# A change to a kernel

A Trainium2 kernel in Tile. Each change is traced through the code before it is run; then its result is given, and at the end why.

## The inputs

From the reference program:

~~~python
D_MODEL = 1024
BATCH = 1
SEQ = 256
DEPTH = 2
CHUNK = 64
CONV_CH = 512
CONV_WIDTH = 3
GLA_HEADS = 4
GLA_DK = 64
GLA_DV = 128
GLA_KW = GLA_HEADS * GLA_DK
GLA_VW = GLA_HEADS * GLA_DV
GATE_RANK = 16
GATE_NORMALIZER = 16.0
GATE_LOG_MIN = -1.0
MIX_WIDTH = CONV_CH + GLA_VW
IN_WIDTH = 3 * CONV_CH + 2 * GLA_KW + 2 * GLA_VW + GATE_RANK
IN_SPLITS = (
    CONV_CH,
    2 * CONV_CH,
    3 * CONV_CH,
    3 * CONV_CH + GLA_KW,
    3 * CONV_CH + 2 * GLA_KW,
    3 * CONV_CH + 2 * GLA_KW + GLA_VW,
    3 * CONV_CH + 2 * GLA_KW + 2 * GLA_VW,
)
D_FF = 2816
N_EXPERTS = 8
TOP_K = 2
D_FF_EXPERT = 2816
N_DENSE = (DEPTH + 1) // 2
N_MOE = DEPTH // 2
DEEPNORM_ALPHA = (2.0 * DEPTH) ** 0.25
DEEPNORM_BETA = (8.0 * DEPTH) ** -0.25
LN_EPS = 1e-5
RMS_EPS = 1e-6
N_A = DEPTH // 2
N_B = DEPTH - N_A
PLE_DIM = 256
FOX_HEADS = 16
FOX_HEAD_DIM = D_MODEL // FOX_HEADS
FOX_IN = 3 * D_MODEL + FOX_HEADS
FOX_GATE_BIAS = 3.0
MLA_HEADS = 16
QK_NOPE_DIM = 128
BLOCK_Q = 128
def setup_inputs(seed=0):
    out = dict(first_inputs(seed))
    for name, value in second_inputs(seed + 1).items():
        if name != "x":
            out[name + "_2"] = value
    return out
def setup_inputs(seed=0):
    import zlib
    import numpy as np
    out = dict(_drawn_inputs(seed))
    spreads = {}
    factors = {'gk_b': 8.0,
     'gla_norm_w': 5.828,
     'ple_b_gate_2': 8.0,
     'fox_b_f_2': 44.576,
     'mla_q_norm_2': 8.0,
     'kv_norm_2': 8.0}
    for name, (base, spread) in spreads.items():
        noise = np.random.default_rng([zlib.crc32(name.encode()), seed]).standard_normal(out[name].shape)
        drawn = base * np.exp(spread * noise) if base else spread * noise
        out[name] = __import__('jax').numpy.asarray(drawn.astype(out[name].dtype))
    for name, factor in factors.items():
        out[name] = (out[name] * factor).astype(out[name].dtype)
    return out
~~~

## The kernel

This version passes the check below. Parts that the changes do not touch are left out, as marked.

~~~python
from collections import deque
from contextlib import ExitStack
import concourse.bass as bass
import concourse.tile as tile
from concourse import mybir
from concourse.masks import make_identity
from concourse._compat import with_exitstack
F32 = mybir.dt.float32
F32R = mybir.dt.float32r
BF16 = mybir.dt.bfloat16
AF = mybir.ActivationFunctionType
ALU = mybir.AluOpType
AX = mybir.AxisListType
PSUM = bass.MemoryType.PSUM
P = 128
D = 1024
S = 256
KB = D // P
DFF = 2816
CW = 256
# ... lines 21 to 65 left out
        self.kern, self.src, self.sizes, self.extra, self.halves, self.raw = kern, src, sizes, extra, [], None
# ... lines 67 to 75 left out
    def __init__(self, kern, t, ps, cols, grow=None, mode="T", r=None):
        self.k, self.t, self.ps, self.cols, self.grow, self.mode = kern, t, ps, cols, grow, mode
# ... lines 78 to 138 left out
class Kern:
# ... lines 140 to 145 left out
        self.rawp = pool("rawp", 4)
        self.wp = pool("wp", 1)
        self.rowp = pool("rowp", 1)
        self.lnp = pool("lnp", 2)
        self.smp = pool("smp", 4)
        self.acp = pool("acp", 2)
        self.pacc = pool("pacc", 4, space=PSUM)
        self.pgu = pool("pgu", 2, space=PSUM)
# ... lines 154 to 166 left out
        self.rate, self.sched, self.at, self.ph = 1, "", 0, ''
        self.mod, self.pend, self.mp, self.known, self.memo = {}, deque(), None, set(), {}
        self.queue, self.ready, self.cur, self.live, self.parts = deque(), deque(), None, 0, 0
    def open_pool(self, name):
        self.mstack = ExitStack()
        self.mp = self.mstack.enter_context(self.tc.tile_pool(name=name, bufs=1))
    def close_pool(self):
        self.mstack.close()
        self.mp = None
    def raw(self, src, f=2048):
        t = self.rawp.tile([P, 2048], F32, tag="raw", name="raw")
# ... lines 178 to 182 left out
        self.sched, self.at, self.ph = TICKS.get(name, ""), 0, name
# ... lines 184 to 256 left out
    def mm3(self, out, xh, xl, yh, yl, first, last):
        mm = self.nc.tensor.matmul
        mm(out, xh, yh, start=first, stop=False)
        mm(out, xh, yl, start=False, stop=False)
        mm(out, xl, yh, start=False, stop=last)
    def split(self, h, l, src):
        self.nc.scalar.copy(h, src)
        self.nc.vector.tensor_tensor(out=l, in0=src, in1=h.bitcast(F32), op=ALU.subtract)
# ... lines 265 to 276 left out
    def to_T(self, t, cols, between=None):
        nc = self.nc
        ts = slice(t * P, t * P + P)
        pts = []
        for hf in range(2):
            pt = self.ptr.tile([P, 512], F32, tag="tr", name="pt")
# ... lines 283 to 286 left out
        for hf in range(2):
            ks = slice(hf * 4, hf * 4 + 4)
# ... lines 289 to 302 left out
    def ada_task(self, layer, vec, q):
        nc = self.nc
        def f():
# ... lines 306 to 309 left out
            def half(i):
                wk = w[:, i * D:(i + 1) * D]
                nc.vector.scalar_tensor_tensor(out=wk, in0=wk, scalar=1.0, in1=self.cond, op0=ALU.mult, op1=ALU.mult,
                                               accum_out=out[:, i:i + 1])
            half(0)
            def rest():
# ... lines 316 to 321 left out
            return rest
# ... lines 323 to 326 left out
    def row_of(self, g, tag):
        nc = self.nc
        row = self.rowp.tile([P, D], F32, tag=tag, name=tag)
        for hf in range(2):
            pt = self.ptr.tile([P, 512], F32, tag="tr", name="pt")
            for i in range(4):
                kb = hf * 4 + i
                nc.tensor.matmul(pt[:, i * P:(i + 1) * P], g[:, kb:kb + 1].to_broadcast([P, P]), self.ident,
                                 start=True, stop=True)
            nc.scalar.copy(row[:, hf * 512:hf * 512 + 512], pt)
# ... lines 337 to 342 left out
    def fold(self, gi, sc, sh, name):
        nc = self.nc
        g, b = self.cols[:, gi:gi + 8], self.cols[:, gi + 8:gi + 16]
        if sc is None:
# ... lines 347 to 353 left out
    def gate_up(self, lh, ll, wg, scale, free, mid=None):
        nc = self.nc
        ps = self.pgu.tile([P, 512], F32, tag="gu", name="gu")
        for kb in range(KB):
# ... lines 358 to 360 left out
            self.mm3(ps, lh(kb), ll(kb), wh[:, sl], wl[:, sl], kb == 0, kb == KB - 1)
# ... lines 362 to 367 left out
        sg = self.acp.tile([P, CW], F32, name="sg")
        nc.scalar.activation(out=sg, in_=ps[:, :CW], func=AF.Silu)
        h = self.acp.tile([P, S + 2], F32, tag="h", name="h")[:, :CW]
        nc.vector.scalar_tensor_tensor(out=h, in0=sg, scalar=scale, in1=ps[:, CW:], op0=ALU.mult, op1=ALU.mult)
        self.tick(self.rate)
        return h
    def gate_up_T(self, wg, i, scale, pool, free, mid=None):
        nc = self.nc
        ps = self.pgu.tile([P, 512], F32, tag="gu", name="gu")
        for kb in range(KB):
            u, hf = wg[kb // 4], (kb % 4) // 2
            wh, wl = u.halves[hf]
            for g in range(2):
                o = (kb % 2) * 512 + g * CW + i * P
                self.mm3(ps[:, g * S:(g + 1) * S], wh[:, o:o + P], wl[:, o:o + P], self.uh[:, kb, :], self.ul[:, kb, :],
# ... lines 383 to 389 left out
        sg = self.acp.tile([P, CW], F32, name="sg")
        nc.scalar.activation(out=sg, in_=ps[:, :S], func=AF.Silu)
        h = self.acp.tile([P, S + 2], F32, tag="h", name="h")[:, :S]
        nc.vector.scalar_tensor_tensor(out=h, in0=sg, scalar=scale, in1=ps[:, S:], op0=ALU.mult, op1=ALU.mult)
        self.tick(2)
        hh = pool.tile([P, S], F32R, name="fh", bufs=6)
        hl = pool.tile([P, S], F32R, name="fl", bufs=6)
        self.split(hh, hl, h)
        return hh, hl
    def turn(self, h):
# ... lines 400 to 402 left out
        hh = self.acp.tile([P, CW], F32R, name="hh")
        hl = self.acp.tile([P, CW], F32R, name="hl")
        self.split(hh, hl, tr[:, :CW])
        return hh, hl
    def down(self, part, wd, acc, first, last, free, norm=None, mid=None, then=None):
# ... lines 408 to 410 left out
        for i, hf in order:
            wh, wl = wd.halves[i]
            hh, hl = part(i)
            sl = slice(hf * 512, hf * 512 + 512)
            self.mm3(acc[hf], hh, hl, wh[:, sl], wl[:, sl], first and i == 0, last and i == 1)
# ... lines 416 to 496 left out
    def proj_tok(self, ps, t, units, kbs=range(KB), free=False, mid=None, width=512):
        ts = slice(t * P, t * P + P)
        for kb in kbs:
# ... lines 500 to 502 left out
            self.mm3(ps[:, :width], self.uh[:, kb, ts], self.ul[:, kb, ts], wh[:, sl], wl[:, sl], kb == 0,
# ... lines 504 to 510 left out
    def proj_T(self, ps, unit, off, m, stride=256, free=False):
        n = KB // len(unit.halves)
        for kb in range(KB):
            wh, wl = unit.halves[kb // n]
            sl = slice((kb % n) * stride + off, (kb % n) * stride + off + m)
            self.mm3(ps, wh[:, sl], wl[:, sl], self.uh[:, kb, :], self.ul[:, kb, :], kb == 0, kb == KB - 1)
# ... lines 517 to 520 left out
    def out_proj(self, units, y, acc, kbs, first, last, free, mid=None, ticks=8):
        for n, kb in enumerate(kbs):
            u, half = units[kb // 2], kb % 2
            for hf in range(2):
# ... lines 525 to 528 left out
                else:
                    (yh, yl), (wh, wl) = y(kb), u.halves[half]
                    self.mm3(acc[hf], yh, yl, wh[:, sl], wl[:, sl], *ends)
# ... lines 532 to 564 left out
    def gla_mixer(self, layer, done, start=None, before_out=None):
        nc, a = self.nc, self.a
        k = {}
        def consts():
# ... lines 569 to 578 left out
            gk2 = k["gk2"] = self.acp.tile([16, S], F32, tag="hh", name="gk2")
            nc.sync.dma_start(out=gk2, in_=a["gk_w2"][layer])
        def evac(t, n, ps):
            if n not in k:
                k[n] = self.lnp.tile([P, 2, 512], F32, tag="r", name="vg")
            if n == 0:
                nc.scalar.copy(k[0][:, t, :], ps)
                return
            sg = k[1]
            nc.scalar.activation(out=sg[:, t, :], in_=ps, func=AF.Silu)
        if start is not None:
# ... lines 590 to 618 left out
                    ps = self.pgu.tile([P, 512], F32, tag="gu", name="gu")
                    self.proj_tok(ps, t, un[2 * n:2 * n + 2], free=t == 1, mid=mid)
                    evac(t, n, ps)
        v, sg = k[0], k[1]
        mp = self.mp
        self.rows(ROW_LN1 + 2 * layer)
        ps = self.pgu.tile([P, 512], F32, tag="gu", name="gu")
        self.proj_T(ps[:16, :S], self.take(), 0, 16, stride=16, free=True)
        glow = self.acp.tile([16, S], F32, tag="hl", name="glow")
        nc.scalar.copy(glow, ps[:16, :S])
# ... lines 629 to 632 left out
        for pr in range(2):
# ... lines 634 to 648 left out
        for pr in range(2):
# ... lines 650 to 660 left out
        for pr in range(2):
# ... lines 662 to 670 left out
        else:
            yh = mp.tile([P, 4, S], F32R, name="yh")
            yl = mp.tile([P, 4, S], F32R, name="yl")
        st, yg = {}, {}
        parts = [lambda: self.gla_turn(kout, st), lambda: self.gla_states(v, e1, st)]
        for t in range(2):
            parts.append(lambda t=t: self.gla_scores(t, q, kin, k["mask"], yg))
            for o in range(2):
                parts.append(lambda t=t, o=o: self.gla_out(t, o, q, v, sg, st, yg))
# ... lines 680 to 682 left out
        for i in range(4):
            for m in range(3):
# ... lines 685 to 687 left out
                ps = self.pgu.tile([P, 512], F32, tag="gu", name="gu")
                self.proj_T(ps[:, :S], u, (n % 2) * P, P, free=n % 2 == 1)
                if m == 0:
                    cc = self.acp.tile([P, S], F32, tag="sg", name="cc")
                    nc.scalar.copy(cc, ps[:, :S])
                elif m == 1:
                    z = self.acp.tile([P, S + 2], F32, tag="h", name="z")
# ... lines 695 to 697 left out
                    zz = self.acp.tile([P, S + 2], F32, tag="h", name="zz")[:, :S]
# ... lines 699 to 703 left out
                else:
                    out = yf[:, i, :] if layer in WHOLE else zz
                    nc.vector.tensor_tensor(out=out, in0=ps[:, :S], in1=zz, op=ALU.mult)
                    if layer not in WHOLE:
                        self.split(yh[:, i, :], yl[:, i, :], zz)
# ... lines 709 to 714 left out
        for t in range(2):
            ts = slice(t * P, t * P + P)
            pt = self.ptr.tile([P, 512], F32, tag="tr", name="pt")
            for h in range(4):
                nc.tensor.transpose(pt[:, h * P:(h + 1) * P], yg[t][:, h * P:(h + 1) * P], self.ident)
            gw = self.cols[:, COL_GNW + layer:COL_GNW + layer + 1]
            yo = pt.rearrange("p (h i) -> p h i", h=4)
# ... lines 722 to 729 left out
        def y(t):
# ... lines 731 to 733 left out
            return lambda kb: ((yh[:, kb, ts], yl[:, kb, ts]) if kb < 4
# ... lines 735 to 771 left out
    def gla_turn(self, kout, st):
        nc = self.nc
        kt = st["kt"] = self.mp.tile([P, 2, 2, P], F32, tag="e2", name="kt")
        for t in range(2):
            pt = self.ptr.tile([P, 512], F32, tag="tr", name="pt")
            for pr in range(2):
                nc.tensor.transpose(pt[:, pr * P:(pr + 1) * P], kout[:, pr, t * P:(t + 1) * P], self.ident)
            nc.scalar.copy(kt[:, t].rearrange("p r d -> p (r d)"), pt[:, :S])
    def gla_states(self, v, eb, st):
        nc, kt = self.nc, st["kt"]
        st["st"] = s = self.mp.tile([P, 3, 2, P], F32, name="state")
        for n in range(3):
            t, o = n // 2, (n % 2) * 64
            pk = self.ptr.tile([P, 512], F32, tag="tr", name="pk")
            for pr in range(2):
                for hh in range(2):
                    h = pr * 2 + hh
                    nc.tensor.matmul(pk[hh * 64:hh * 64 + 64, pr * P:(pr + 1) * P],
                                     kt[o:o + 64, t, pr, hh * 64:hh * 64 + 64],
# ... lines 791 to 799 left out
    def gla_scores(self, t, q, kin, mask, yg):
        nc = self.nc
        ts = slice(t * P, t * P + P)
        yg[t] = self.mp.tile([P, 512], F32, tag=("bc", "e1")[t], name="y")
        scs = yg["s", t] = self.mp.tile([P, 2, 2, P], F32, tag="e3", name="scs")
        for o in (0, 1):
            os = slice(o * 64, o * 64 + 64)
            pscore = self.ptr.tile([P, 512], F32, tag="tr", name="pscore")
            for pr in range(2):
                nc.tensor.matmul(pscore[:, pr * P:(pr + 1) * P], kin[os, pr, ts], q[os, pr, ts],
# ... lines 810 to 812 left out
    def gla_out(self, t, o, q, v, sg, st, yg):
        nc = self.nc
        y, scs, s = yg[t], yg["s", t], st["st"]
        os = slice(o * 64, o * 64 + 64)
        po = self.pacc.tile([P, 512], F32, tag="acc", name="po")
        for pr in range(2):
            h = pr * 2 + o
            ps = slice(pr * P, pr * P + P)
            for n in (2 * t, 2 * t + 1):
# ... lines 822 to 824 left out
                if n > 0:
                    nc.tensor.matmul(po[r:r + 64, ps], q[os, pr, n * 64:n * 64 + 64], s[os, n - 1, pr, :],
                                     start=False, stop=True)
        ms = self.smp.tile([P, 4], F32, name="ms")
        for pr in range(2):
# ... lines 830 to 834 left out
        for pr in range(2):
            h = pr * 2 + o
            hs = slice(h * P, (h + 1) * P)
            nc.vector.scalar_tensor_tensor(out=y[:, hs], in0=sg[:, t, hs], scalar=rs[:, pr:pr + 1],
                                           in1=po[:, pr * P:(pr + 1) * P], op0=ALU.mult, op1=ALU.mult)
    def want_moe(self):
        gu, dn = self.a["moe_gu"], self.a["moe_dn"]
# ... lines 842 to 849 left out
    def moe_consts(self):
# ... lines 851 to 859 left out
        io32 = self.acp.tile([P, P], mybir.dt.int32, tag="sg", name="io32")
# ... lines 861 to 870 left out
        ps = self.ptr.tile([P, 512], F32, tag="tr", name="pr")
# ... lines 872 to 878 left out
    def moe(self, L, rank, sel, gc, bc, grow, done):
# ... lines 880 to 883 left out
        mp = self.mp
        sm = lambda name, shape: mp.tile(shape, F32, name=name)
        self.load_ahead(*[lambda: mp.tile([P, 1024], F32, tag="xs", name="xsr", bufs=5)] * 2,
                        lambda: self.rowp.tile([P, D], F32, tag="G", name="rawg"),
                        lambda: self.rowp.tile([P, D], F32, tag="B", name="rawb"))
        s1, s2, tmp, W, pos = (sm(n, [P, 2, 8]) for n in ("s1", "s2", "tmp", "W", "pos"))
        ps = self.pgu.tile([P, 512], F32, tag="gu", name="gu")
# ... lines 891 to 919 left out
        cuts = self.rowp.tile([P, 2, 2, CW], F32R, tag="cond", name="cuts")
# ... lines 921 to 929 left out
        def turn_choice(pr, So):
            for e in range(2):
                i = 2 * pr + e
                ST[i] = mp.tile([P, S], F32R, tag="ST", name="ST", bufs=3)
                pt = self.ptr.tile([P, 512], F32, tag="tr", name="pt")
                for t in range(2):
                    nc.tensor.transpose(pt[:, t * P:t * P + P], So[:, t, e * P:(e + 1) * P].bitcast(F32), self.ident)
                nc.scalar.copy(ST[i], pt[:, :S])
        def gather(pr, So, part):
            e = 2 * pr
            if part == 0:
                xs[e] = tuple(mp.tile([P, KB, P], F32R, tag="xs", name="xs", bufs=5) for _ in range(2))
                xs[e + 1] = mp.tile([P, KB, P], F32, tag="xs", name="xf", bufs=5)
            uu = self.lnp.tile([P, 2, S], F32, tag="ut", name="uu")
# ... lines 944 to 958 left out
            ks = slice(part * 2, part * 2 + 2)
            h, l = xs[e]
            nc.vector.tensor_copy(h[:, ks, :], uu[:, :, 0:P])
            nc.vector.tensor_tensor(out=l[:, ks, :], in0=uu[:, :, 0:P], in1=h[:, ks, :].bitcast(F32), op=ALU.subtract)
            nc.vector.tensor_copy(xs[e + 1][:, ks, :], uu[:, :, P:])
        def split_second(e):
            f = xs[e]
            h = mp.tile([P, KB, P], F32R, tag="xs", name="xs", bufs=5)
            nc.scalar.copy(h, f)
            l = mp.tile([P, KB, P], F32R, tag="xs", name="xs", bufs=5)
            nc.vector.tensor_tensor(out=l, in0=f, in1=h.bitcast(F32), op=ALU.subtract)
            xs[e] = h, l
        def combine(e, acc):
            st = ST.pop(e)
            y = {}
            def cut(q):
                y[q] = cuts[:, q % 2, 0, :], cuts[:, q % 2, 1, :]
                self.split(*y[q], acc[q // 2][:, (q % 2) * CW:(q % 2) * CW + CW])
            def add(q):
                sl = slice(q * CW, q * CW + CW)
                yh, yl = y.pop(q)
                pc = self.pgu.tile([P, 512], F32, tag="gu", name="comb")
                for t in range(2):
                    ts = slice(t * P, t * P + P)
                    ps = pc[:, t * CW:t * CW + CW]
                    nc.tensor.matmul(ps, st[:, ts], yh, start=True, stop=False)
                    nc.tensor.matmul(ps, st[:, ts], yl, start=False, stop=True)
# ... lines 986 to 998 left out
        def base(t):
            rh = end["h", t] = mp.tile([P, D], F32R, tag="xs", name="rh", bufs=5)
            rl = end["l", t] = (cuts.rearrange("p a b c -> p (a b c)") if t else
                                mp.tile([P, D], F32R, tag="xs", name="rl", bufs=5))
            self.split(rh, rl, racc[t])
        def slot_weights(e):
# ... lines 1005 to 1011 left out
            nc.scalar.copy(end["i"], self.ident)
        def sums():
# ... lines 1014 to 1020 left out
            for n in ("h", "l"):
                end[n] = mp.tile([P, D], F32R, tag="xs", name="y" + n, bufs=5)
        def share(acc, hf):
            sl = slice(hf * 512, hf * 512 + 512)
            f = self.lnp.tile([P, 4, P], F32, tag="ut", name="yf").rearrange("p a b -> p (a b)")
            nc.vector.scalar_tensor_tensor(out=f, in0=acc[hf], scalar=end["w"][:, 0:1],
                                           in1=grow()[:, sl], op0=ALU.mult, op1=ALU.mult)
            self.split(end["h"][:, sl], end["l"][:, sl], f)
# ... lines 1029 to 1052 left out
        racc = [self.lnp.tile([P, D], F32, tag="r", name="racc") for _ in range(2)]
# ... lines 1054 to 1058 left out
        for i in range(n + 1):
# ... lines 1060 to 1106 left out
            if i:
# ... lines 1108 to 1112 left out
                if j == NCH - 1 and e < NE - 1:
                    cut, add = combine(e, acc.pop(e))
                    for q in range(5):
                        todo.append((cut, add, q))
# ... lines 1117 to 1121 left out
    def overflow(self, mp, cmi, gc, bc, W, pos, racc, ov):
# ... lines 1123 to 1127 left out
        ut = mp.tile([P, KB, P], F32, tag="xs", name="uto", bufs=5)
        wov = [mp.tile([P, D], F32, tag="xs", name="wov", bufs=5) for _ in range(2)]
        ps = self.pgu.tile([P, 512], F32, tag="gu", name="gu")
        acc = self.acc2()
        tr = self.ptr.tile([P, 512], F32, tag="tr", name="trh")
        sg = self.acp.tile([P, CW], F32, name="sg")
        h = self.acp.tile([P, S + 2], F32, tag="h", name="h")[:, :CW]
        hT = self.acp.tile([P, CW], F32, tag="hh", name="hT")
# ... lines 1136 to 1138 left out
        def tile(t):
            ts = slice(t * P, t * P + P)
            xn = wov[0]
            nc.vector.tensor_tensor(out=xn.rearrange("p (k i) -> p k i", k=KB), in0=self.uh[:, :, ts].bitcast(F32),
                                    in1=self.ul[:, :, ts].bitcast(F32), op=ALU.add)
            for kb in range(KB):
                nc.tensor.transpose(tr[:, :P], xn[:, kb * P:(kb + 1) * P], self.ident)
                nc.scalar.activation(out=ut[:, kb, :], in_=tr[:, :P], func=AF.Identity,
                                     scale=gc[:, kb:kb + 1], bias=bc[:, kb:kb + 1])
            with tc.For_i(0, 8, 1) as e:
                for j in range(NCH):
                    for kq in range(4):
                        g = load(wov[kq % 2], a["moe_gu"][bass.ds(e, 1), j, kq // 2], (kq % 2) * 1024)
                        for kb in (2 * kq, 2 * kq + 1):
                            nc.tensor.matmul(ps, ut[:, kb, :], g[:, (kb % 2) * 512:(kb % 2) * 512 + 512],
                                             start=kb == 0, stop=kb == KB - 1)
                    d = [load(wov[i], a["moe_dn"][bass.ds(e, 1), j], i * 1024) for i in range(2)]
                    nc.scalar.activation(out=sg, in_=ps[:, :CW], func=AF.Silu)
                    nc.vector.tensor_tensor(out=h, in0=ps[:, CW:], in1=sg, op=ALU.mult)
                    for i in range(2):
                        nc.tensor.transpose(tr[:, i * P:(i + 1) * P], h[:, i * P:(i + 1) * P], self.ident)
                    nc.scalar.copy(hT, tr[:, :CW])
                    for i in range(2):
                        for hf in range(2):
                            nc.tensor.matmul(acc[hf], hT[:, i * P:(i + 1) * P], d[i][:, hf * 512:hf * 512 + 512],
                                             start=j == 0 and i == 0, stop=j == NCH - 1 and i == 1)
                for hf in range(2):
                    sl = slice(hf * 512, hf * 512 + 512)
                    nc.vector.scalar_tensor_tensor(out=racc[t][:, sl], in0=acc[hf], scalar=ov[:, t, 0:1],
                                                   in1=racc[t][:, sl], op0=ALU.mult, op1=ALU.add)
                nc.vector.tensor_copy(nx[:, 0:7], ov[:, t, 1:8])
                nc.vector.tensor_copy(ov[:, t, 0:7], nx[:, 0:7])
# ... lines 1171 to 1173 left out
    def att_consts(self):
        nc, cp = self.nc, self.cp
        mb = self.acp.tile([P, P], F32, tag="sg", name="maskf")
# ... lines 1177 to 1179 left out
        self.maskb = cp.tile([P, P], BF16, name="maskb")
        nc.gpsimd.tensor_copy(self.maskb, mb)
        self.identb = cp.tile([P, P], BF16, name="identb")
        nc.gpsimd.tensor_copy(self.identb, self.ident)
        self.identr = cp.tile([16, 16], F32R, name="identr")
        nc.scalar.copy(self.identr, self.ident[:16, :16])
    def softmax(self, Sx, cum, scale):
        nc = self.nc
        m = self.smp.tile([P, 2], F32, name="m")
        nb = self.smp.tile([P, 2], F32, name="nb")
        sm = self.smp.tile([P, 2], F32, name="sm")
        sl = (slice(0, P), slice(P, 3 * P))
        for t in range(2):
            nc.vector.reduce_max(out=m[:, t:t + 1], in_=Sx[:, sl[t]], axis=AX.X)
        if cum is None:
            nc.vector.tensor_scalar(out=nb, in0=m, scalar1=-scale, scalar2=None, op0=ALU.mult)
# ... lines 1196 to 1202 stand in the diff
        nc.vector.reciprocal(sm, sm)
        for t in range(2):
# ... lines 1205 to 1216 stand in the diff
        mm = self.nc.tensor.matmul
        mm(out[:, 0:P], v(0), pT[:, 0:P], start=True, stop=True)
        mm(out[:, P:2 * P], v(0), pT[:, P:2 * P], start=True, stop=False)
        mm(out[:, P:2 * P], v(1), pT[:, 2 * P:3 * P], start=False, stop=True)
    def want_fox(self):
        w = self.a["fox_in"]
# ... lines 1223 to 1229 left out
    def fox(self, done, row):
# ... lines 1231 to 1233 left out
        def values(t, hf):
# ... lines 1235 to 1239 left out
            ps = self.pgu.tile([P, 512], F32, tag="gu", name="gu")
            self.proj_tok(ps, t, uv[2 * hf:2 * hf + 2], free=t == 1, mid=mid)
            if t not in v:
                v[t] = self.lnp.tile([P, D], F32, tag="r", name="v")
            nc.scalar.copy(v[t][:, hf * 512:hf * 512 + 512], ps)
# ... lines 1245 to 1247 left out
        mp = self.mp
        self.rows(row)
        ps = self.pgu.tile([P, 512], F32, tag="gu", name="gu")
        values(1, 1)
        self.proj_T(ps[:16, :S], self.take(), 0, 16, stride=16, free=True)
        f = self.acp.tile([16, S], F32, tag="hh", name="f")
        e = self.acp.tile([16, S], F32, tag="hl", name="e")
# ... lines 1255 to 1260 left out
        one = self.acp.tile([16, S], F32, tag="hl", name="one")
        nc.gpsimd.memset(one, 1.0)
        cum = self.acp.tile([16, S], F32, tag="hh", name="cum")
        nc.vector.tensor_tensor_scan(out=cum, data0=one, data1=f, initial=0.0, op0=ALU.mult, op1=ALU.add)
        nq = mp.tile([16, 3 * P], F32, tag="prob", bufs=2, name="nq")
        nc.vector.tensor_scalar(out=nq[:, 0:P], in0=cum[:, 0:P], scalar1=-1.0, scalar2=None, op0=ALU.mult)
        nc.vector.tensor_scalar(out=nq[:, P:3 * P], in0=cum, scalar1=-1.0, scalar2=None, op0=ALU.mult)
        nqh = mp.tile([16, 3 * P], F32R, name="nqh")
        nql = mp.tile([16, 3 * P], F32R, name="nql")
        self.split(nqh, nql, nq)
        cumt = mp.tile([P, 2, 16], F32, name="cumt")
        yh = mp.tile([P, 8, S], F32R, name="yh")
        yl = mp.tile([P, 8, S], F32R, name="yl")
        def turn_cum():
            pt = self.ptr.tile([P, 512], F32, tag="tr", name="pt")
            for t in range(2):
                nc.tensor.transpose(pt[:, t * 16:t * 16 + 16], cum[:, t * P:(t + 1) * P], self.ident[:16, :16])
            nc.vector.tensor_copy(cumt.rearrange("p t h -> p (t h)"), pt[:, :32])
        def proj(pr):
            u = self.take()
            q = self.acp.tile([P, S], F32, tag="sg", name="q")
            k = self.acp.tile([P, S + 2], F32, tag="h", name="k")[:, :S]
            ps = self.pgu.tile([P, 512], F32, tag="gu", name="gu")
# ... lines 1284 to 1286 left out
            ps = self.pgu.tile([P, 512], F32, tag="gu", name="gu")
            self.proj_T(ps[:, :S], u, P, P, free=True)
            nc.scalar.copy(k, ps[:, :S])
            self.tick()
            return q, k
        def scores(pr, q, k, between):
            ps = []
            for o in range(2):
                if o:
                    between()
                h = 2 * pr + o
                os = slice(o * 64, o * 64 + 64)
                Sx = self.pacc.tile([P, 512], F32, tag="acc", name="score")
                lb = self.identr[:, h:h + 1].to_broadcast([16, P])
                mm = nc.tensor.matmul
                mm(Sx[:, 0:3 * P], lb, nqh, start=True, stop=False)
                mm(Sx[:, 0:3 * P], lb, nql, start=False, stop=False)
                mm(Sx[:, 0:P], q[os, 0:P], k[os, 0:P], start=False, stop=False)
                mm(Sx[:, P:3 * P], q[os, P:S], k[os, :], start=False, stop=False)
                mm(Sx[:, 0:P], self.identb, self.maskb, start=False, stop=False)
                mm(Sx[:, 2 * P:3 * P], self.identb, self.maskb, start=False, stop=True)
                ps.append(self.softmax(Sx, cumt[:, :, h], 1.0))
            return ps
        def value(pr, pTs):
            po = self.pgu.tile([P, 512], F32, tag="gu", name="gu")
# ... lines 1312 to 1314 left out
            self.split(yh[:, pr, :], yl[:, pr, :], po[:, :S])
        def y(t):
            ts = slice(t * P, t * P + P)
            return lambda kb: (yh[:, kb, ts], yl[:, kb, ts])
        qk, pTs = proj(0), None
        turn_cum()
        for pr in range(8):
            ps = scores(pr, *qk, lambda: pTs and value(pr - 1, pTs))
# ... lines 1323 to 1329 left out
            pTs = [self.prob_T(p) for p in ps]
# ... lines 1331 to 1334 left out
    def rms_T(self, src, n, gcol, h, l, t):
        nc = self.nc
        cn = self.lnp.tile([P, 4, P], F32, tag="ut", name="cn").rearrange("p a b -> p (a b)")
# ... lines 1338 to 1342 left out
        def rest():
            pt = self.ptr.tile([P, 512], F32, tag="tr", name="pt")
            nb = n // P
            ts = slice(t * P, t * P + P)
            for i in range(nb):
                nc.tensor.transpose(pt[:, i * P:(i + 1) * P], cn[:, i * P:(i + 1) * P], self.ident)
            cf = self.lnp.tile([P, 4, P], F32, tag="ut", name="cf")[:, :nb, :]
            for i in range(nb):
                nc.scalar.activation(out=cf[:, i, :], in_=pt[:, i * P:(i + 1) * P], func=AF.Identity,
                                     scale=self.cols[:, gcol + i:gcol + i + 1])
            nc.vector.tensor_copy(h[:, :, ts], cf)
            nc.vector.tensor_tensor(out=l[:, :, ts], in0=cf, in1=h[:, :, ts].bitcast(F32), op=ALU.subtract)
        return rest
    def want_kv(self):
        for k in range(2):
            self.want(self.a["kv_dn"][k], (640, 640))
    def shared_kv(self, t):
        nc, a = self.nc, self.a
# ... lines 1361 to 1369 stand in the diff
        ts = slice(t * P, t * P + P)
        ps = self.pgu.tile([P, 512], F32, tag="gu", name="gu")
        self.proj_tok(ps, t, self.ukv, free=t == 1, width=320)
        kr = self.acp.tile([P, 2, 64], F32, tag="hh", name="kr")
        t1 = self.acp.tile([P, 64], F32, tag="hl", name="t1")
        c, s = cs[:, 0:32], cs[:, 32:64]
        x1, x2 = ps[:, 256:288], ps[:, 288:320]
        tt = nc.vector.tensor_tensor
        tt(out=t1[:, 0:32], in0=x2, in1=s, op=ALU.mult)
        tt(out=t1[:, 32:64], in0=x1, in1=s, op=ALU.mult)
        tt(out=kr[:, 0, 0:32], in0=x1, in1=c, op=ALU.mult)
        tt(out=kr[:, 0, 32:64], in0=x2, in1=c, op=ALU.mult)
        tt(out=kr[:, 0, 0:32], in0=kr[:, 0, 0:32], in1=t1[:, 0:32], op=ALU.subtract)
        tt(out=kr[:, 0, 32:64], in0=kr[:, 0, 32:64], in1=t1[:, 32:64], op=ALU.add)
        nc.vector.tensor_copy(kr[:, 1, :], kr[:, 0, :])
        fin = self.rms_T(ps[:, :256], 256, COL_KVN, self.ckh, self.ckl, t)
# ... lines 1386 to 1392 stand in the diff
        a = self.a
        for k in range(2):
            self.want(a["mla_dq"][k], (768, 768))
        for g in range(10):
            if g > 1:
                self.want(a["mla_o"][g - 2])
            if g < 8:
                self.want(a["kv_up"][g], (1024,))
                self.want(a["mla_uq"][g], (768, 384))
    def mla(self, done, row):
        nc, tc, a = self.nc, self.tc, self.a
        scale = 192.0 ** -0.5
        c = {}
        def opened():
# ... lines 1407 to 1412 stand in the diff
                nc.gpsimd.tensor_copy(perm[:, b * 32:b * 32 + 32], self.ident[:, s * 32:s * 32 + 32])
            e = self.smp.tile([P, 4], F32, name="m")
            nc.scalar.activation(out=e, in_=self.neghalf, func=AF.Exp)
            c["cqh"] = mp.tile([P, 3, S], F32R, name="cqh")
            c["cql"] = mp.tile([P, 3, S], F32R, name="cql")
        ud = self.take(2)
        def down_q(t, mid=None):
            ps = self.pgu.tile([P, 512], F32, tag="gu", name="gu")
            self.proj_tok(ps, t, ud, free=t == 1, width=384, mid=mid)
            return self.rms_T(ps[:, :384], 384, COL_QN, c["cqh"], c["cql"], t)
        def val(kv):
            v = self.mp.tile([P, 2, 2 * P], F32, name="v", bufs=2)
            kvh, kvl = kv.halves[0]
            ps = self.pgu.tile([P, 512], F32, tag="gu", name="gu")
            for t in range(2):
                ts = slice(t * P, t * P + P)
                for kb in range(2):
                    sl = slice(kb * 512 + 256, kb * 512 + 512)
                    self.mm3(ps[:, t * S:(t + 1) * S], self.ckh[:, kb, ts], self.ckl[:, kb, ts], kvh[:, sl],
                             kvl[:, sl], kb == 0, kb == 1)
            nc.scalar.copy(v.rearrange("p t d -> p (t d)"), ps)
            return v
        def keys(kv):
            wh, wl = kv.halves[0]
            ps = self.pgu.tile([P, 512], F32, tag="gu", name="gu")
            for h in range(2):
                for kb in range(2):
# ... lines 1440 to 1449 stand in the diff
                sl = slice((kb % 2) * 384 + o, (kb % 2) * 384 + o + m)
                self.mm3(ps, wh[:, sl], wl[:, sl], c["cqh"][:, kb, :], c["cql"][:, kb, :], kb == 0, kb == 2)
# ... lines 1452 to 1490 stand in the diff
            h = z % 2
            po = self.pgu.tile([P, 512], F32, tag="gu", name="gu")
            self.pv(po[:, :S], lambda kt: v[:, kt, h * P:(h + 1) * P], pT)
            if z < 8:
                ys[z] = (self.mp.tile([P, S], F32R, name="yh", bufs=3), self.mp.tile([P, S], F32R, name="yl", bufs=3))
            else:
                ys[z] = self.uh[:, z - 8, :], self.ul[:, z - 8, :]
            self.split(*ys[z], po[:, :S])
        uo, acc = {}, {}
        def out(z, t, free):
            if z // 2 not in uo:
                uo[z // 2] = self.take()
            if t not in acc:
                acc[t] = self.acc2()
            wh, wl = uo[z // 2].halves[z % 2]
            yh, yl = ys[z]
            ts = slice(t * P, t * P + P)
            for hf in range(2):
                sl = slice(hf * 512, hf * 512 + 512)
                self.mm3(acc[t][hf], yh[:, ts], yl[:, ts], wh[:, sl], wl[:, sl], z == 0, z == 15)
# ... lines 1511 to 1514 left out
        v, qr, qn, kn, us = {0: val(kv)}, {}, {}, {}, {0: uq}
        self.tick(0)
        self.nxt()
        kn[0] = keys(kv)
# ... lines 1519 to 1525 left out
        f1()
        kn[1] = keys(kv)
        self.tick(0)
        qr[0], rest = rope(uq)
        qn[0] = queries(uq)
        rest()
# ... lines 1532 to 1538 stand in the diff
            self.tick(0)
            if z > 1:
                out(z - 2, 0, False)
            self.tick()
            if h == 0 and g < 7:
                if g + 1 not in us:
                    kv, us[g + 1] = self.take(2)
                qr[g + 1], rest = rope(us[g + 1])
            if h == 1 and g < 7:
                qn[g + 1] = queries(us[g + 1])
            self.tick(0)
            if 1 < z < hold + 2:
                out(z - 2, 1, True)
            self.tick()
            if h == 0 and g < 7:
                rest()
                if g + 1 not in v:
                    v[g + 1] = val(kv)
# ... lines 1557 to 1563 stand in the diff
        out(15, 0, False)
        n0 = done(0, acc[0])
        n0.stats()
        n0.scale_all()
        for z in range(hold + 1, 16):
            out(z, 1, True)
            self.tick()
# ... lines 1571 to 1581 left out
    def ple(self, i, done, row):
        nc, a = self.nc, self.a
        c = {}
        def opened():
# ... lines 1586 to 1588 left out
            pT = mp.tile([P, 2 * S], F32, name="pT")
            nc.sync.dma_start(out=pT, in_=a["ple_p"][i])
            ph = c["ph"] = mp.tile([P, 2 * S], F32R, name="ph")
            pl = c["pl"] = mp.tile([P, 2 * S], F32R, name="pl")
            self.split(ph, pl, pT)
        ug = self.take(4)
        d = {}
        def gate(t, hf, mid=None):
            ps = self.pgu.tile([P, 512], F32, tag="gu", name="gu")
            self.proj_tok(ps, t, ug[2 * hf:2 * hf + 2], free=t == 1, mid=mid)
            sl = slice(hf * 512, hf * 512 + 512)
            if t not in d:
                d[t] = self.mp.tile([P, D], F32, tag="delta", name="delta", bufs=2)
            nc.vector.tensor_tensor(out=d[t][:, sl], in0=ps, in1=self.pleb[:, sl], op=ALU.add)
            nc.scalar.activation(out=d[t][:, sl], in_=d[t][:, sl], func=AF.Sigmoid)
        def emb(t, hf):
            sl = slice(hf * 512, hf * 512 + 512)
            ps = self.pacc.tile([P, 512], F32, tag="acc", name="pp")
            for kb in range(2):
                wh, wl = c["up"].halves[kb]
                ks = slice(kb * S + t * P, kb * S + t * P + P)
                self.mm3(ps, c["ph"][:, ks], c["pl"][:, ks], wh[:, sl], wl[:, sl], kb == 0, kb == 1)
# ... lines 1611 to 1637 left out
    def load_ahead(self, *tiles):
# ... lines 1639 to 1641 left out
        for i, u in enumerate(units[-len(tiles) // 2:]):
            u.raw = []
            for m in range(2):
                t = tiles[2 * i + m]()
                self.nc.sync.dma_start(out=t, in_=u.src[:, m * 1024:m * 1024 + 1024])
                u.raw.append(t)
    def plan_first(self):
# ... lines 1649 to 1656 left out
        for u, n in zip(units, (1,) * 8 + (2, 2) + (0,) * 3 + (1, 0) * 16 + (0,) + (1,) * 11 + (0,) * 6):
            self.queue.append(u)
# ... lines 1659 to 1661 left out
            LOG.setdefault("q", []).append(n)
            for _ in range(min(n, len(tasks))):
                self.queue.append(tasks.popleft())
# ... lines 1665 to 1678 left out
    def first(self):
# ... lines 1680 to 1682 left out
        self.cond = self.row_of(self.condc, "cond")
# ... lines 1684 to 1692 left out
        for t in range(2):
            z = self.lnp.tile([P, KB, P], F32, tag="r", name="xT")
            for hf in range(2):
                pt = self.ptr.tile([P, 512], F32, tag="tr", name="pt")
                for i in range(4):
                    kb = hf * 4 + i
                    nc.tensor.transpose(pt[:, i * P:(i + 1) * P], x[:, t, kb * P:(kb + 1) * P], self.ident)
                nc.scalar.copy(z[:, hf * 4:hf * 4 + 4, :].rearrange("p k t -> p (k t)"), pt)
            xT.append(z)
        self.moe_consts()
        self.att_consts()
        def modulate(q, t):
            sc, sh = self.mod[0, 1], self.mod[0, 0]
            ks = slice(2 * q, 2 * q + 2)
            ut = xT[t][:, ks, :]
# ... lines 1708 to 1711 left out
            self.split(self.uh[:, ks, ts], self.ul[:, ks, ts], ut)
# ... lines 1713 to 1736 left out
        class Norm1(Norm):
            def logits(self, hf):
                k = self.k
                if hf == 0:
                    self.lg = k.pgu.tile([P, 512], F32, tag="gu", name="lg")
                pt = k.ptr.tile([P, 512], F32, tag="tr", name="pt")
                ut = k.lnp.tile([P, 4, P], F32, tag="ut", name="ut")
                for i in range(4):
                    kb = hf * 4 + i
                    nc.tensor.transpose(pt[:, i * P:(i + 1) * P], self.r[:, kb * P:(kb + 1) * P], k.ident)
                nc.scalar.copy(ut.rearrange("p i t -> p (i t)"), pt)
# ... lines 1748 to 1750 left out
            def settle(self):
# ... lines 1752 to 1759 left out
                gt = k.acp.tile([P, 8, 8], F32, tag="sg", name="gt")
                eq = k.acp.tile([P, 8, 8], F32, tag="sg", name="eq")
# ... lines 1762 to 1778 left out
            def scales(self):
                ts = slice(self.t * P, self.t * P + P)
                for hf in range(2):
                    sl = slice(hf * 512, hf * 512 + 512)
                    self.scale(sl)
                    nc.scalar.copy(self.k.uh[:, hf * 4:hf * 4 + 4, ts],
                                   self.r[:, sl].rearrange("p (k i) -> p k i", k=4))
            def low(self):
                k, ts = self.k, slice(self.t * P, self.t * P + P)
                for hf in range(2):
                    ks = slice(hf * 4, hf * 4 + 4)
                    nc.vector.tensor_tensor(out=k.ul[:, ks, ts],
                                            in0=self.r[:, hf * 512:hf * 512 + 512].rearrange("p (k i) -> p k i", k=4),
                                            in1=k.uh[:, ks, ts].bitcast(F32), op=ALU.subtract)
# ... lines 1793 to 1809 left out
    def second(self, layers=range(2)):
# ... lines 1811 to 1814 left out
        for l in layers:
            n = 4 * l + 5
            i = 4 * l
            rest = {}
            if l == 1:
                self.nxt()
                rest[0] = self.shared_kv(0)
            def early(i):
                rest[i - 1]()
                if i == 1:
                    rest[1] = self.shared_kv(1)
# ... lines 1826 to 1834 left out
            def hook(j):
                if j == 3:
                    self.rows(ROW_LNB + 2 * (i + 2))
                if j == 4:
                    self.pleb = self.rowp.tile([P, D], F32, tag="grow", name="pleb")
# ... lines 1840 to 1859 left out
def _layout(inputs):
# ... lines 1861 to 1877 left out
    c.append(np.pad(g("fox_b_f_2")[0], (0, P - 16))[:, None])
# ... lines 1879 to 1889 left out
    r.append(np.pad(g("gla_norm_w").reshape(-1), (0, D - 256)))
    r.append(g("c")[0])
# ... lines 1892 to 1909 left out
    for l in range(2):
        w = wi[l]
        cb, cc, ch, q, k, v, gg, lo = np.split(w, [512, 1024, 1536, 1792, 2048, 2560, 3072], axis=1)
# ... lines 1913 to 1915 left out
        us.append(np.concatenate([rhs(vg) if l else rows2(vg), lhs(q), lhs(k), lhs(conv)]))
        low.append(lo.reshape(8, P, 16).transpose(1, 0, 2).reshape(P, 128))
# ... lines 1918 to 1952 left out
    A["rope_T"] = np.stack([np.concatenate([cos.T] * 4), np.concatenate([-sin.T, sin.T] * 2)])
# ... lines 1954 to 1969 left out
~~~

## The check

Each version is built for the chip and then run in the instruction-level simulator with its race detector on. The run must end, and the outputs must be finite and agree with the reference within bounds. A version can fail by a data race, a semaphore race, a deadlock, NaN or inf, wrong values, a read of memory that it has not written, or a refusal by the build. The simulator fills memory that was never written with NaN and refuses most reads of bytes that still belong to an earlier tile. Tile gives a tile its slot at its first write; tiles of one tag take their slots in the order in which the code first writes them, while other ready work may be reordered; a deadlock over slots is found when the kernel is built.

## Change 1, to the kernel above

~~~diff
--- before.py
+++ after.py
@@ -1196,7 +1196,7 @@
         else:
             nc.vector.tensor_tensor(out=m, in0=m, in1=cum, op=ALU.add)
             nc.vector.tensor_tensor(out=nb, in0=cum, in1=m, op=ALU.subtract)
-        pr = self.mp.tile([P, 3 * P], F32, name="prob", bufs=2)
+        pr = self.mp.tile([P, 3 * P], F32, name="prob", bufs=2 if cum is not None else 1)
         for t in range(2):
             nc.scalar.activation(out=pr[:, sl[t]], in_=Sx[:, sl[t]], func=AF.Exp, scale=scale, bias=nb[:, t:t + 1],
                                  accum_out=sm[:, t:t + 1])
@@ -1205,12 +1205,12 @@
             nc.vector.tensor_scalar(out=pr[:, sl[t]], in0=pr[:, sl[t]], scalar1=sm[:, t:t + 1], scalar2=None,
                                     op0=ALU.mult)
         return pr
-    def prob_T(self, pr):
+    def prob_T(self, pr, bufs=2):
         nc = self.nc
         pt = self.ptr.tile([P, 512], F32, tag="tr", name="ptp")
         for i in range(3):
             nc.tensor.transpose(pt[:, i * P:(i + 1) * P], pr[:, i * P:(i + 1) * P], self.ident)
-        pT = self.mp.tile([P, 3 * P], F32, name="pT", bufs=2)
+        pT = self.mp.tile([P, 3 * P], F32, name="pT", bufs=bufs)
         nc.scalar.copy(pT, pt[:, :3 * P])
         return pT
     def pv(self, out, v, pT):
@@ -1361,9 +1361,8 @@
         if t == 0:
             ck = self.rowp.tile([P, 2, 2, S], F32R, tag="grow", name="ck")
             self.ckh, self.ckl = ck[:, 0], ck[:, 1]
-            kr = self.rowp.tile([P, 3, S], F32, tag="cond", name="krope")
-            self.krT, self.cosT, self.sinT = kr[:, 0, :], kr[:, 1, :], kr[:, 2, :]
-            nc.sync.dma_start(out=kr[:, 1:3, :], in_=a["rope_T"].rearrange("a p s -> p a s"))
+            krT = self.rowp.tile([P, 2, S], F32R, tag="cond", name="krT")
+            self.krh, self.krl = krT[:, 0], krT[:, 1]
             self.ukv = self.take(2)
         cs = self.acp.tile([P, 64], F32, tag="sg", name="cs")
         nc.sync.dma_start(out=cs, in_=a["rope_tok"][:, t, :])
@@ -1386,7 +1385,7 @@
         def rest():
             pt = self.ptr.tile([P, 512], F32, tag="tr", name="pt")
             nc.tensor.transpose(pt[:, :P], kr.rearrange("p a r -> p (a r)"), self.ident)
-            nc.scalar.copy(self.krT[:, ts], pt[:, :P])
+            self.split(self.krh[:, ts], self.krl[:, ts], pt[:, :P])
             fin()
         return rest
     def want_mla(self):
@@ -1407,6 +1406,9 @@
             self.nxt()
             self.open_pool("mla")
             mp = self.mp
+            kr = self.lnp.tile([P, 2, S], F32, tag="r", name="krope")
+            self.cosT, self.sinT = kr[:, 0, :], kr[:, 1, :]
+            nc.sync.dma_start(out=kr, in_=a["rope_T"].rearrange("a p s -> p a s"))
             perm = c["perm"] = mp.tile([P, P], F32, name="perm")
             for b in range(4):
                 s = b ^ 1
@@ -1440,10 +1442,11 @@
                     sl = slice(kb * 512 + h * P, kb * 512 + h * P + P)
                     self.mm3(ps[:, h * S:(h + 1) * S], wh[:, sl], wl[:, sl], self.ckh[:, kb, :], self.ckl[:, kb, :],
                              kb == 0, kb == 1)
-            kn = self.mp.tile([P, 2, S], F32, name="kn", bufs=2)
-            nc.scalar.copy(kn.rearrange("p h s -> p (h s)"), ps)
+            kh = self.mp.tile([P, 2, S], F32R, name="kh")
+            kl = self.mp.tile([P, 2, S], F32R, name="kl")
+            self.split(kh.rearrange("p h s -> p (h s)"), kl.rearrange("p h s -> p (h s)"), ps)
             kv.free_all()
-            return kn
+            return kh, kl
         def up_q(ps, uq, o, m):
             for kb in range(3):
                 wh, wl = uq.halves[kb // 2]
@@ -1452,39 +1455,39 @@
         def rope(uq):
             ps = self.pgu.tile([P, 512], F32, tag="gu", name="gu")
             up_q(ps[:, :S], uq, 256, P)
+            qh, ql = (self.mp.tile([P, S], F32R, name=n, bufs=2) for n in ("qrh", "qrl"))
             xr = self.acp.tile([P, S], F32, tag="hh", name="xr")
             nc.scalar.copy(xr, ps[:, :S])
-            qr = self.mp.tile([P, S], F32, name="qr", bufs=2)
+            qr = self.acp.tile([P, S], F32, tag="hl", name="qr")
             nc.vector.tensor_tensor(out=qr, in0=ps[:, :S], in1=self.cosT, op=ALU.mult)
             def rest():
                 pr = self.pgu.tile([P, 512], F32, tag="gu", name="pr")
                 nc.tensor.matmul(pr[:, :S], c["perm"], xr, start=True, stop=True)
-                x2 = self.acp.tile([P, S], F32, tag="hl", name="x2")
+                x2 = self.acp.tile([P, S], F32, tag="hh", name="x2")
                 nc.vector.tensor_tensor(out=x2, in0=pr[:, :S], in1=self.sinT, op=ALU.mult)
                 nc.vector.tensor_tensor(out=qr, in0=qr, in1=x2, op=ALU.add)
-            return qr, rest
+                self.split(qh, ql, qr)
+            return (qh, ql), rest
         def queries(uq):
             ps = self.pgu.tile([P, 512], F32, tag="gu", name="gu")
             qn = []
             for h in range(2):
                 up_q(ps[:, h * S:(h + 1) * S], uq, h * P, P)
             for h in range(2):
-                q = self.acp.tile([P, S], F32, tag="sg", name="qn")
-                nc.scalar.copy(q, ps[:, h * S:(h + 1) * S])
-                qn.append(q)
+                qh = self.acp.tile([P, S], F32R, tag="sg", name="qnh")
+                ql = self.acp.tile([P, S + 2], F32R, tag="h", name="qnl")[:, :S]
+                self.split(qh, ql, ps[:, h * S:(h + 1) * S])
+                qn.append((qh, ql))
             uq.free_all()
             return qn
         def scores(qr, h, qn, kn):
             Sx = self.ptr.tile([P, 512], F32, tag="tr", name="score")
             os = slice(h * 64, h * 64 + 64)
-            rq = qr[os, :]
             mm = nc.tensor.matmul
-            mm(Sx[:, 0:P], qn[:, 0:P], kn[:, 0:P], start=True, stop=False)
-            mm(Sx[:, 0:P], rq[:, 0:P], self.krT[os, 0:P], start=False, stop=False)
-            mm(Sx[:, 0:P], self.identb, self.maskb, start=False, stop=True)
-            mm(Sx[:, P:3 * P], qn[:, P:S], kn, start=True, stop=False)
-            mm(Sx[:, P:3 * P], rq[:, P:S], self.krT[os, :], start=False, stop=False)
-            mm(Sx[:, 2 * P:3 * P], self.identb, self.maskb, start=False, stop=True)
+            for o, ts, ks in ((slice(0, P), slice(0, P), slice(0, P)), (slice(P, 3 * P), slice(P, S), slice(0, S))):
+                self.mm3(Sx[:, o], qn[0][:, ts], qn[1][:, ts], kn[0][:, h, ks], kn[1][:, h, ks], True, False)
+                self.mm3(Sx[:, o], qr[0][os, ts], qr[1][os, ts], self.krh[os, ks], self.krl[os, ks], False, False)
+                mm(Sx[:, o.stop - P:o.stop], self.identb, self.maskb, start=False, stop=True)
             return self.softmax(Sx, None, scale)
         ys = {}
         def value(z, v, pT):
@@ -1532,7 +1535,7 @@
         hold = 10
         for z in range(16):
             g, h = z // 2, z % 2
-            pr = scores(qr[g], h, qn[g][h], kn[g][:, h, :])
+            pr = scores(qr[g], h, qn[g][h], kn[g])
             self.tick()
             if z > 0:
                 value(z - 1, v[(z - 1) // 2], pT)
@@ -1557,7 +1560,7 @@
             if h == 1 and g < 7 and g + 1 not in kn:
                 kn[g + 1] = keys(kv)
             self.tick(0)
-            pT = self.prob_T(pr)
+            pT = self.prob_T(pr, 1)
         out(14, 0, False)
         value(15, v[7], pT)
         out(hold, 1, True)
~~~

### Trace

1. The diff in order.
   - softmax: `prob` has two slots with `cum`, one without.
   - prob_T: a `bufs` argument sets the slots of `pT`.
   - shared_kv: the `cond` row slot now holds `krT`, [P,2,S] F32R, seen as `krh` and `krl`. The rope table's DMA leaves it.
   - rest of shared_kv: `self.split(...)` from the transposed PSUM tile replaces one copy.
   - opened: `krope` [P,2,S] F32 in `lnp` tag `r`, with the DMA of `rope_T`.
   - keys: `kh`, `kl` F32R without `bufs`, so one slot each, replacing `kn` with two.
   - rope: `qrh`, `qrl` with two slots. `qr` moves to acp `hl` and `x2` to `hh`.
   - queries: pairs in `sg` and `h`.
   - scores: mm3 groups in a loop. The call passes `kn[g]` whole.
   - prob_T is called with 1.

2. Space in the mla pool, per partition. `prob` loses 1536 B and `pT` 1536 B. `kn` gave 2 x 2048 B, and `kh` + `kl` take 4096 B. `qr` gave 2 x 1024 B, and `qrh` + `qrl` take 4096 B. The net change is -1024 B. `hh`, `hl`, `sg` and `h` hold 256- or 258-column tiles already, `r` already holds [P, D], and `cond` holds [P, D]. Space does not grow.

3. Slots of `prob` and `pT`. Within the mla pool every softmax passes `None` and every prob_T passes 1. Fox passes `cumt` and the default 2, matching its own `nq` with `tag="prob", bufs=2`. With one slot, pr(z) is written in scores(z), and pr(z-1) was last read by prob_T(z-1) at the end of the previous trip. pT(z) is written at the end of trip z, after value(z-1) read pT(z-1). At the last trip, z = 15, `value(15, v[7], pT)` reads after the loop, and no later write follows. These close in program order.

4. Names in shared_kv. `krh[:, ts]` and `krl[:, ts]` are written for t = 0 and t = 1 by the two rests, so all 256 columns are written. split has one PSUM input, `pt`, and one SBUF input, `h.bitcast(F32)`. The Trainium skill's PSUM page allows VectorE at most one tensor input from PSUM, which holds. The old `krT` readers printed are all replaced.

5. `krope` in tag `r`. lnp has two slots. Does anything hold both during mla? Fox holds both with `v[t]`, and gla both with k[0] and k[1], so no row tile of that tag is kept across a whole phase. The earlier norm's tiles come free when it ends, and the DMA's first write waits for that. Inside mla the next printed claimants would be the norms made by `done(0, acc[0])`, after the loop. The last rope is qr[7], whose rest() runs at z = 12 (g = 6, h = 0), so `krope` is free before then. cosT is read in rope, traced after opened() as c["perm"] must be. The call to opened is in lines left out.

6. rope by hand, g = 0. xr takes an `hh` slot and qr an `hl` slot. In rest(), pr = perm x xr, x2 takes the other `hh` slot, and qr += x2 in place. split then writes qh and ql, both full [P,S]. The next rope's xr needs one `hh` slot, and the first xr is free after the perm matmul. qr[g+1] is written at z = 2g. qr[g] is live until z = 2g+1, and qr[g-1] was last read at 2g-1. Two slots suffice.

7. queries. Four tiles fill both `sg` and both `h` slots. queries(g+1) is called at z = 2g+1, after scores(z) consumed qn[g][1]. The `h` tile is 258 wide and sliced to 256, and split writes exactly those columns. `cs` in `sg` and the shared_kv tiles in `hh`/`hl` end earlier.

8. scores by hand. First trip: o = 0:128, q columns 0:128, keys 0:128, then the mask on `o.stop - P:o.stop` = 0:128. Second: o = 128:384, q columns 128:256, keys 0:256, and the mask on 256:384. Shapes agree with the outputs (128 and 256 columns). mm3's flags `True, False` put start on its first matmul only, and the rope terms follow with no start. The second start clears the bits of the whole bank (the Trainium skill's PSUM page), but the first region's group has had its last matmul by then, so nothing of it is lost. Both factors at h = 1 start at partition 64, `qr[0][os, ts]` with `krh[os, ks]`, K = 64. The full-height matmuls beside them share the array rows, as the removed code's did, and TensorE matmuls complete in program order per that skill's TensorE page. `kn[0][:, h, ks]` picks the head inside [P,2,S], which matches the changed call. The product is hi·hi + hi·lo + lo·hi, so the values are as good as intended.

9. Slots of `kh` and `kl`. Before the loop, `kn[0] = keys(kv)` and `kn[1] = keys(kv)` are both traced, yet one slot exists. kh(1) must wait until kh(0) is released, after scores(0) and scores(1), which come later in the code. Does scores(0) or scores(1) depend on keys(1)?
   - keys(1)'s matmuls run and hold one `gu` slot until its split.
   - The other `gu` slot must serve rope ps, then queries ps, then rest's pr, then rope(1) ps and its pr at z = 0. Each is evacuated to acp or mla tiles before the next is needed, and none needs two at once. Slots come from a free pool, so the held one is passed over.
   - value(0), also in `gu`, is traced after scores(1).
   - Tag `tr` runs score0, ptp0, score1, and none of these waits on kh(1).
   - qn[0] and qr[0] rest on uq and cq alone.
   
   So scores(0) and scores(1) become ready without kh(1). The split of keys(1) merely moves after them, then scores(2) reads it. No cycle appears.

10. The same tiles later. kn[2] is written at z = 3, after scores(3), the last reader of kn[1]. kn[7] is written at z = 13, after scores(13). These are in code order.

11. Weighing. No fault is found. The riskiest change is the single slot of `kh`/`kl` against two keys() calls ahead of the loop. A deadlock at build would need scores(0) or scores(1) to wait on the second keys. Step 9 closes this, as the line `value(z - 1, v[(z - 1) // 2], pT)` is the first later use that follows scores(1), and the earlier `gu` tiles pass through one slot. The remaining doubt is in the lines left out around those two calls. The forecast is that it passes, with deadlock as the second possibility.

Verdict before the run: it passes the check (chance of passing: 72 in 100).

### Result

The version deadlocked.

~~~text
DeadlockException: Deadlock detected!
Tile raw_20340 (needed by I-20341, InstDMACopy from kernel.py::178) is waiting for a slot of tag 'raw' (without tag= or offset=, a tile's tag is its name) of pool 'rawp' (bufs=4); all of that tag's slots are held by raw_20059, raw_20239, raw_20256, raw_20262.
Tile kh_20138 (needed by I-20140, InstTensorCopy from kernel.py::263) is waiting for a slot of tag 'kh' (without tag= or offset=, a tile's tag is its name) of pool 'mla' (bufs=1); all of that tag's slots are held by kh_20028.
Tile gu_20158 (needed by I-20159, InstMatmult from kernel.py::259) is waiting for a slot of tag 'gu' (without tag= or offset=, a tile's tag is its name) of pool 'pgu' (bufs=2); all of that tag's slots are held by gu_20125, gu_20142.
If the tiles on a line above must be live at the same time, raise bufs= for their tag or give some of them another tag.
  line 1970, in kernel: nc = _build(arrays)
  line 1964, in _build: with tile.TileContext(nc) as tc:
~~~

## Trying a fix

`kh_20138` needs the one slot that `kh_20028` of keys(0) holds until scores(1). Counted back over keys' twelve matmuls, `gu_20125` is the PSUM tile of keys(1), which its split cannot release; after it come rope's `gu_20142` and queries' waiting `gu_20158`. Rope's copy into `xr` stands behind the blocked ACT copy I-20140, which likely keeps `gu_20142` held. No slot is left for queries(0), so scores(0) and scores(1) never run. `raw_20340` likely waits as a result. The fault is that `kh` and `kl` lost the second slot of `kn`. A second pair must be live before the loop. `bufs=2` would add 4096 B; the `ut` tag of `lnp` has two 2048 B slots, unused in printed code between f1() and done().

~~~diff
--- before.py
+++ after.py
@@ -1443,6 +1443,6 @@
                     self.mm3(ps[:, h * S:(h + 1) * S], wh[:, sl], wl[:, sl], self.ckh[:, kb, :], self.ckl[:, kb, :],
                              kb == 0, kb == 1)
-            kh = self.mp.tile([P, 2, S], F32R, name="kh")
-            kl = self.mp.tile([P, 2, S], F32R, name="kl")
+            kh, kl = (self.lnp.tile([P, 2, S], F32R, tag="ut", name=n) if len(kn) % 2 else
+                      self.mp.tile([P, 2, S], F32R, name=n) for n in ("kh", "kl"))
             self.split(kh.rearrange("p h s -> p (h s)"), kl.rearrange("p h s -> p (h s)"), ps)
             kv.free_all()
~~~

Odd pairs use `ut`, even pairs the mla pool. keys(1) can then split before the scores, and pair g+2 is written only after the last score of pair g. Neither the space nor the point where kv is freed changes. The risk is a left-out user of `ut` during the loop, such as a task run by a tick, or a left-out line that removes entries from `kn`. Both look less likely than a pass. Chance of passing: 80 in 100.

The patched version passed the check.

The run confirms that a second slot for each second pair clears the build and that the values hold; the patched version was not run on a chip. The patch cures the fault and keeps the split products. It gives up the free use of `ut` during the loop, and `len(kn) % 2` ties the pool to the call order. `bufs=2` on `kh` and `kl` is another place to mend, if its 4096 B fit. That no left-out line uses `ut` in the loop or removes entries from `kn` was a guess. Two readings were not tested alone: that `raw_20340` waits as a result, and that the blocked ACT copy is what keeps `gu_20142` held. The message names the held slots and not the reason.

## Why change 1 failed

A tile waits for its slot while all slots of its tag are held, and a held slot is released only after its tile's last use, here a read. The message states the waits, and the two keys() calls ahead of the loop supply the order. Before the change `kn` had `bufs=2`, which let the second pair be written before scores(0) had read the first.

On a chip. The build stops while the instructions are being ordered, so no program exists and nothing reaches a chip.

The trace in hindsight. Step 9 raised the right question and closed it wrongly. It wrote "qn[0] and qr[0] rest on uq and cq alone" and, of the tiles in the other `gu` slot, "Each is evacuated to acp or mla tiles before the next is needed". `qn[0]` also rests on a `gu` tile. The step assumed that the rope tile drains without asking which engine drains it. The printed code has `nc.scalar.copy(xr, ps[:, :S])` following keys(1)'s `self.nc.scalar.copy(h, src)` on ScalarE, the very copy the step had just left waiting for its slot. "Merely moves after them" took it for granted that ScalarE's later work could go round the stalled copy.

Step 11 repeated that closure ("the earlier `gu` tiles pass through one slot") and put the remaining doubt on lines left out, while the two calls and the change from `bufs=2` to one slot were printed. Step 2's -1024 B, and the slot counts of steps 3, 6, 7 and 10, stand on a recount.

To carry over. When a change cuts a tag's slots, count the tiles of that tag written before the first tile's last reader. If they outnumber the slots, follow what the stalled write pins (here a PSUM slot and likely its engine's later copies) and ask whether any reader of the first tile needs any of it.
